# A change to a kernel

A Trainium2 kernel in raw Bass. Each change is traced through the code before it is run; then its result is given, and at the end why.

## The inputs

From the reference program:

~~~python
D_MODEL = 1024
BATCH = 1
SEQ = 512
DEPTH = 2
MIX_WIDTH = D_MODEL
SGU_CHUNK = 128
SGU_WIDTH = MIX_WIDTH // 2
SGU_GROUPS = 4
SGU_GROUP_DIM = SGU_WIDTH // SGU_GROUPS
ATT_WIDTH = MIX_WIDTH - SGU_WIDTH
ATT_HEAD_DIM = 64
ATT_HEADS = ATT_WIDTH // ATT_HEAD_DIM
IDX_HEADS = 4
IDX_HEAD_DIM = 64
TOPK_MAX = 256
ROPE_THETA = 500000.0
ROPE_FRACTION = 4
D_FF = 2816
Q_BLOCK = 128
RMS_EPS = 1e-6
N_MOD = 9
OFF_SGU_U = 0
OFF_SGU_V = OFF_SGU_U + SGU_WIDTH
OFF_Q = OFF_SGU_V + SGU_WIDTH
OFF_K = OFF_Q + ATT_WIDTH
OFF_V = OFF_K + ATT_WIDTH
OFF_IQ = OFF_V + ATT_WIDTH
OFF_IK = OFF_IQ + IDX_HEADS * IDX_HEAD_DIM
OFF_IW = OFF_IK + IDX_HEAD_DIM
PROJ_WIDTH = OFF_IW + IDX_HEADS
DEPTH_2 = 1
MEM_LEN = 256
HEAD_DIM = 64
LRU_WIDTH = D_MODEL // 2
LRU_BLOCKS = 8
LRU_BLOCK_W = LRU_WIDTH // LRU_BLOCKS
CONV_W = 4
LRU_C = 8.0
MOBA_HEADS = 4
MOBA_WIDTH = MOBA_HEADS * HEAD_DIM
MOBA_BLOCK = 256
MOBA_TOPK = 3
Q_CHUNK = 128
MEM_HEADS = 4
MEM_WIDTH = MEM_HEADS * HEAD_DIM
def setup_inputs(seed=0):
    out = dict(first_inputs(seed))
    for name, value in second_inputs(seed + 1).items():
        if name != "x":
            out[name + "_2"] = value
    return out
def setup_inputs(seed=0):
    import zlib
    import numpy as np
    out = dict(_drawn_inputs(seed))
    spreads = {}
    factors = {'ada_b': 2.798,
     'norm_ffn1': 8.0,
     'norm_mix': 5.538,
     'sgu_b': 8.0,
     'norm_ffn2': 8.0,
     'ffn1_norm_2': 6.474,
     'mix_norm_2': 4.797,
     'mem_norm_2': 8.0,
     'lru_conv_b_2': 10.167,
     'lru_a_b_2': 64.0,
     'lru_x_b_2': 45.988,
     'moba_q_norm_2': 27.766,
     'moba_k_norm_2': 24.904,
     'mem_q_norm_2': 8.0,
     'mem_k_norm_2': 8.0,
     'ffn2_norm_2': 21.596}
    for name, (base, spread) in spreads.items():
        noise = np.random.default_rng([zlib.crc32(name.encode()), seed]).standard_normal(out[name].shape)
        drawn = base * np.exp(spread * noise) if base else spread * noise
        out[name] = __import__('jax').numpy.asarray(drawn.astype(out[name].dtype))
    for name, factor in factors.items():
        out[name] = (out[name] * factor).astype(out[name].dtype)
    return out
~~~

## The kernel

This version passes the check below. Parts that the changes do not touch are left out, as marked.

~~~python
import numpy as np
import concourse.bass as bass
from concourse import mybir
from concourse.alu_op_type import AluOpType as ALU
F32 = mybir.dt.float32
F32R = mybir.dt.float32r
I32 = mybir.dt.int32
ACT = mybir.ActivationFunctionType
AX = mybir.AxisListType
P = 128
D = 1024
T = 512
TT = T // P
KD = D // P
DFF = 2816
LAYERS = 2
COLS = 256
FT = DFF // P
FT_A = 12
FT_B = FT - FT_A
UNIT = KD * COLS
UNIT_A = FT_A * COLS
UNIT_B = FT_B * COLS
# ... lines 24 to 26 left out
OUT_UNITS = D // COLS
FFN_UNITS = IN_UNITS + 2 * OUT_UNITS
N_MOD = 9
HD = 64
HEADS = 8
IDX_HEADS = 4
TOPK = T // 4
EPS = 1e-6
# ... lines 35 to 40 left out
L_FFN2 = L_MIX + MIX1_PROJ + OUT_UNITS
# ... lines 42 to 44 left out
S_FFN2 = S_MIX + MIX2_PROJ + OUT_UNITS
# ... lines 46 to 61 left out
def memory(nc):
# ... lines 63 to 72 left out
    m.wraw = at("wraw", 96 * K, [2, UNIT_A])
    m.wH = at("wH", 120 * K, [2, UNIT_A], F32R)
    m.wL = at("wL", 144 * K, [2, UNIT_A], F32R)
    m.mod_big = at("mod_big", 48 * K, [4, 4, D])
# ... lines 77 to 85 left out
    spare = UNIT * 4
    m.other = [at(f"other{j}", 96 * K + j * UNIT_A * 4 + spare, [2, T]) for j in range(2)]
    m.lowA = [at(f"lowA{j}", 120 * K + j * UNIT_A * 4 + spare, [2, T], F32R) for j in range(2)]
    m.lowB = [at(f"lowB{j}", 144 * K + j * UNIT_A * 4 + spare, [2, T], F32R) for j in range(2)]
# ... lines 90 to 92 left out
    m.memkL = at("memkL", 144 * K + UNIT_A * 4 + spare, [2, 256], F32R)
# ... lines 94 to 96 left out
    m.mem = at("mem", 72 * K, [KD, 256])
# ... lines 98 to 111 left out
    m.sq = at("sq", g + 8 * K, [2, T])
    m.acc = at("acc", g + 12 * K, [T])
# ... lines 114 to 126 left out
    m.mod_w = at("mod_w", a, [MOD_SLOTS, D])
    m.c = at("c", a + 8 * K, [D])
# ... lines 129 to 155 left out
    m.warm = small("warm", [P], F32R)
# ... lines 157 to 173 left out
    m.one = m.ones[:, 0:1]
    m.bank = [nc.alloc_psum_tensor(f"bank{i}", [P, 512], F32) for i in range(8)]
# ... lines 176 to 178 left out
def sp_units(sp, m, s, src, u0, n, size):
    with sp.Fori(0, n // 2) as i:
        for j in range(2):
            sp.wait_ge(s.low, u0 + 2 * i + j + 1)
            sp.dma_start(m.wraw[:, j, 0:size], src(2 * i + j)).then_inc(s.full[j], 16)
def sp_unit(sp, m, s, src, u, size):
    sp.wait_ge(s.low, u + 1)
    sp.dma_start(m.wraw[:, u % 2, 0:size], src).then_inc(s.full[u % 2], 16)
def pool_low(pool, nc, m, s, u0, n, size):
    with pool.Fori(0, n // 2) as i:
        for j in range(2):
            pool.wait_ge(s.high, u0 + 2 * i + j + 1)
            nc.gpsimd.tensor_tensor(m.wL[:, j, 0:size], m.wraw[:, j, 0:size], f(m.wH[:, j, 0:size]), ALU.subtract)\
                .then_inc(s.low, 1)
def pool_unit(pool, nc, m, s, j):
    return nc.gpsimd.tensor_tensor(m.wL[:, j, 0:UNIT], m.wraw[:, j, 0:UNIT], f(m.wH[:, j, 0:UNIT]), ALU.subtract)
def act_high(act, nc, m, s, u, j, pair, size):
    act.wait_ge(s.full[j], 16 * (pair + 1))
    act.wait_ge(s.mm, 2 * u + 2)
    nc.scalar.activation(m.wH[:, j, 0:size], m.wraw[:, j, 0:size], ACT.Copy).then_inc(s.high, 1)
def act_next(act, nc, m, s, u, size):
    if size:
        act_high(act, nc, m, s, u + 2, u % 2, (u + 2) // 2, size)
def keep_warm(nc, m, bank, n):
    for _ in range(n):
        nc.tensor.matmul(m.bank[bank][:], m.warm[:], m.warm[:].unsqueeze(1).to_broadcast([P, TT, P]), start=True, stop=True)
# ... lines 205 to 207 left out
    return nc.tensor.matmul(out, a[1], b[0], start=False, stop=last)
def pe_tiles(pe, nc, m, s, u, slot, banks, right, rows, waits=None, by_row=False):
    pe.wait_ge(s.low, u + 3)
    order = [(k, j) for k in range(rows) for j in range(2)] if by_row else [(k, j) for j in range(2) for k in range(rows)]
    for n, (k, j) in enumerate(order):
        if waits and j == 0:
            waits(k)
        at = k * COLS + j * P
        w = m.wH[:, slot, at:at + P], m.wL[:, slot, at:at + P]
        mm = pe_3(nc, banks[j], w, right(k), k == 0, k == rows - 1)
        if k == rows - 1:
            mm.then_inc(s.mm, 1)
def pe_rows(pe, nc, m, s, u, left, outs):
    pe.wait_ge(s.low, u + 3)
    for tt, out in enumerate(outs):
        for k in range(KD):
            hi, lo = left(k)
            w = [x[:, u % 2, k * COLS:(k + 1) * COLS] for x in (m.wH, m.wL)]
            mm = pe_3(nc, out, (hi[:, tt * P:(tt + 1) * P], lo[:, tt * P:(tt + 1) * P]), w, k == 0, k == KD - 1)
# ... lines 227 to 264 stand in the diff
        act.wait_ge(s.var, self.n + 1)
        nc.scalar.activation(m.nr[:, 0:tt], m.nv[:, 0:tt], ACT.Sqrt).then_inc(s.rt, 1)
    def pe_spread(self, pe, nc, m, s):
        pe.wait_ge(s.dg, self.n + 1)
        for tt in range(self.tokens // P):
            mm = nc.tensor.matmul(m.bank[7][:, tt * P:(tt + 1) * P], m.nr[:, tt:tt + 1].to_broadcast([P, P]), m.ident,
                                  start=True, stop=True)
        mm.then_inc(s.spread, 1)
        keep_warm(nc, m, self.warm_bank, self.warm[2])
    def dve_scale(self, dve, nc, m, s, k, scale):
        if k == 0:
            dve.wait_ge(s.spread, self.n + 1)
        if 8 * self.a + k >= 4:
            dve.wait_ge(s.hl, 8 * self.a + k - 3)
        w = self.tokens
        nc.vector.scalar_tensor_tensor(out=m.t[:, k % 4, 0:w], in0=self.src(m)[:, k], scalar=scale(k), in1=m.bank[7][:, 0:w],
                                       op0=ALU.mult, op1=ALU.mult).then_inc(s.tt, 1)
    def dve_low(self, dve, nc, m, s, k, hL, hH, shift):
        dve.wait_ge(s.hh, 8 * self.a + k + 1)
        t = m.t[:, k % 4, 0:self.tokens]
        if shift:
            nc.vector.scalar_tensor_tensor(out=hL, in0=t, scalar=shift(k), in1=f(hH), op0=ALU.add, op1=ALU.subtract)\
                .then_inc(s.hl, 1)
        else:
            nc.vector.tensor_tensor(hL, t, f(hH), ALU.subtract).then_inc(s.hl, 1)
    def dve_apply(self, dve, nc, m, s, hH, hL, scale, shift=None):
        self.dve_scale(dve, nc, m, s, 0, scale)
        self.dve_scale(dve, nc, m, s, 1, scale)
        for k in range(KD):
            self.dve_low(dve, nc, m, s, k, hL(k), hH(k), shift)
            if k + 2 < KD:
                self.dve_scale(dve, nc, m, s, k + 2, scale)
    def act_apply(self, act, nc, m, s, hH, shift=None):
        for k in range(KD):
# ... lines 299 to 305 stand in the diff
    dve.drain()
    nc.vector.scalar_tensor_tensor(out=t, in0=r, scalar=-0.5, in1=r, op0=ALU.mult, op1=ALU.mult)
    dve.drain()
    nc.vector.tensor_tensor(t, t, v, ALU.mult)
    dve.drain()
    return nc.vector.scalar_tensor_tensor(out=r, in0=t, scalar=1.5, in1=r, op0=ALU.add, op1=ALU.mult)
class Ffn:
    def __init__(self, n, u0, y0, norm, after, ahead):
        self.n, self.u0, self.y0, self.norm, self.after, self.ahead = n, u0, y0, norm, after, ahead
        self.ua, self.ub = u0 + IN_A, u0 + IN_A + OUT_UNITS
        self.uc = self.ub + IN_B
        self.f0 = FT * n
    def pe_group(self, pe, nc, m, s, u, f, waits=None):
        h = lambda k: (m.hH[:, k], m.hL[:, k])
        pe.wait_ge(s.silu, f + 2)
        pe_tiles(pe, nc, m, s, u, 0, [m.bank[0][:], m.bank[1][:]], h, KD, waits, by_row=waits is not None)
        pe.wait_ge(s.ufree, f + 2)
        pe_tiles(pe, nc, m, s, u + 1, 1, [m.bank[2][:], m.bank[3][:]], h, KD)
    def pe_out(self, pe, nc, m, s, u, rows, g0, y):
# ... lines 325 to 328 left out
        with pe.Fori(0, OUT_UNITS // 2) as i:
# ... lines 330 to 332 left out
    def pe(self, pe, nc, m, s):
# ... lines 334 to 336 left out
        with pe.Fori(1, IN_A // 2) as i:
            self.pe_group(pe, nc, m, s, self.u0 + 2 * i, self.f0 + 2 * i)
        self.pe_out(pe, nc, m, s, self.ua, FT_A, self.f0, self.y0)
        with pe.Fori(0, IN_B // 2) as i:
            self.pe_group(pe, nc, m, s, self.ub + 2 * i, self.f0 + FT_A + 2 * i)
        self.pe_out(pe, nc, m, s, self.uc, FT_B, self.f0 + FT_A, self.y0 + KD)
    def act_group(self, act, nc, m, s, u, pair, f, size):
        for j in range(2):
            act.wait_ge(s.mm, 4 + 2 * u + j + 1)
            act.wait_ge(s.ufree, f + j + 1)
            nc.scalar.activation(m.sg[:, j], m.bank[j][:], ACT.Silu).then_inc(s.silu, 1)
        act_high(act, nc, m, s, u + 2, 0, pair + 1, size)
        act_high(act, nc, m, s, u + 3, 1, pair + 1, size)
    def act(self, act, nc, m, s):
        for u, n, f, after in ((self.u0, IN_A, self.f0, UNIT_A), (self.ub, IN_B, self.f0 + FT_A, UNIT_B)):
            with act.Fori(0, n // 2 - 1) as i:
                self.act_group(act, nc, m, s, u + 2 * i, u // 2 + i, f + 2 * i, UNIT)
            last = n - 2
            self.act_group(act, nc, m, s, u + last, (u + last) // 2, f + last, after)
# ... lines 356 to 365 stand in the diff
            dve.wait_ge(s.silu, 2 + f0 + j + 1)
            dve.wait_ge(s.mm, 4 + 2 * u + 2 + j + 1)
            nc.vector.tensor_tensor(m.gut[:, j], m.sg[:, j], m.bank[2 + j][:], ALU.mult).then_inc(s.ufree, 1)
            dve.drain()
            nc.vector.tensor_copy(m.guH[:, tile + j], m.gut[:, j])
            dve.drain()
            nc.vector.tensor_tensor(m.guL[:, tile + j], m.gut[:, j], f(m.guH[:, tile + j]), ALU.subtract).then_inc(s.gu, 1)
    def dve(self, dve, nc, m, s, gate, mod=None, half_gate=None):
        if not mod:
            with dve.Fori(0, IN_A // 2) as i:
                self.dve_group(dve, nc, m, s, self.u0 + 2 * i, self.f0 + 2 * i, 2 * i)
        else:
            with dve.Fori(0, IN_A // 4) as i:
                for g in range(2):
                    mod.dve_half(dve, nc, m, s, mod.in_a, i, g)
                    self.dve_group(dve, nc, m, s, self.u0 + 4 * i + 2 * g, self.f0 + 4 * i + 2 * g, 4 * i + 2 * g)
                mod.dve_take(dve, nc, m, mod.in_a + i)
        if half_gate is not None:
            dve_half_gate(dve, nc, m, half_gate)
        dve_update(dve, nc, m, s, self.ua, gate)
        if mod and mod.in_b is not None:
# ... lines 387 to 399 left out
        dve_update(dve, nc, m, s, self.uc, gate, self.after)
    def sp(self, sp, m, s, w_in, w_a, w_b, mod=None):
        def two(u, src, at):
            for j in range(2):
                sp.wait_ge(s.low, u + at + j + 1)
                sp.dma_start(m.wraw[:, j, 0:UNIT], src(at + j)).then_inc(s.full[j], 16)
        def chunks(u, src, n, first, then):
            two(u, src, 0)
            with sp.Fori(0, n - 1) as i:
                two(u, src, 4 * i + 2)
                mod.sp_half(sp, m, s, first, i, 0)
                two(u, src, 4 * i + 4)
                mod.sp_half(sp, m, s, first, i, 1)
            two(u, src, 4 * n - 2)
# ... lines 414 to 416 left out
        if mod:
            chunks(self.u0, w_in, IN_A // 4, mod.in_a, lambda: sp_units(sp, m, s, w_a, self.ua, 2, UNIT_A))
            sp_units(sp, m, s, lambda i: w_a(2 + i), self.ua + 2, OUT_UNITS - 2, UNIT_A)
        else:
            sp_units(sp, m, s, w_in, self.u0, IN_A, UNIT)
            sp_units(sp, m, s, w_a, self.ua, OUT_UNITS, UNIT_A)
        if mod and mod.in_b is not None:
            last = lambda: sp_units(sp, m, s, lambda i: w_in(IN_UNITS - 2 + i), self.uc - 2, 2, UNIT)
            chunks(self.ub, lambda i: w_in(IN_A + i), IN_B // 4, mod.in_b, last)
            sp_units(sp, m, s, w_b, self.uc, 2, UNIT_B)
            mod.sp_half(sp, m, s, mod.in_b, IN_B // 4, 0)
            mod.sp_half(sp, m, s, mod.in_b, IN_B // 4, 1)
            sp_units(sp, m, s, lambda i: w_b(2 + i), self.uc + 2, OUT_UNITS - 2, UNIT_B)
        else:
            sp_units(sp, m, s, lambda i: w_in(IN_A + i), self.ub, IN_B, UNIT)
            sp_units(sp, m, s, w_b, self.uc, OUT_UNITS, UNIT_B)
def dve_half_gate(dve, nc, m, chunk):
    dve.drain()
    nc.vector.tensor_scalar(m.gate[:], m.mod[:, chunk * KD:(chunk + 1) * KD], 0.5, None, ALU.mult)
    dve.drain()
def dve_update(dve, nc, m, s, u, gate, after=None):
    dve.drain()
    for d in range(KD):
# ... lines 440 to 447 stand in the diff
        self.w, self.in_a, self.in_b = w, in_a, in_b
    def sp_half(self, sp, m, s, first, i, g):
        for k in range(4):
            n = KD * first + 4 * g + k
            sp.wait_ge(s.mod_used, KD * i + n + 1)
            sp.dma_start(m.mod_w[:, k % 2], self.w[first + i, 4 * g + k]).then_inc(s.mod_full[k % 2], 16)
    def dve_half(self, dve, nc, m, s, first, i, g):
        dve.drain()
        for k in range(4):
            dve.wait_ge(s.mod_full[k % 2], 16 * (4 * (first + i) + 2 * g + k // 2 + 1))
            mod_sum(nc, m, m.mod_w[:, k % 2], 4 * g + k).then_inc(s.mod_used, 1)
    def dve_take(self, dve, nc, m, c):
        at = c * KD
        dve.drain()
        nc.vector.tensor_tensor(m.mod[:, bass.ds(at + 2 * KD, KD)], m.red[:], m.mod_b[:, bass.ds(at, KD)], ALU.add)
        dve.drain()
def mod_sum(nc, m, w, k):
    return nc.vector.tensor_tensor_reduce(out=w, in0=w, in1=m.c[:], scale=1.0, scalar=0.0, op0=ALU.mult, op1=ALU.add,
                                          accum_out=m.red[:, k:k + 1])
WARM = (2, 1, 1, 0)
class Attention:
    N = TT * HEADS
    def __init__(self, head, value, parts):
        self.head, self.value, self.parts = head, value, parts
# ... lines 472 to 475 left out
    def of(self, n):
        q, k, mask, tiles = self.head(n % HEADS, n // HEADS)
        return q, k, mask, tiles * P, tiles
    def pe(self, pe, nc, m, s):
        def scores(n):
# ... lines 481 to 485 left out
            keep_warm(nc, m, 2 + n % 3, WARM[n // HEADS])
            pe_3(nc, m.bank[2 + n % 3][:, 0:w], q, k, True, True).then_inc(s.sc, 1)
        def turn(n):
            _, _, _, w, tiles = self.of(n)
# ... lines 490 to 492 left out
            for b in range(tiles):
                mm = nc.tensor.transpose(m.bank[5 + n % 3][:, b * P:(b + 1) * P], m.p[:, n % 3, b * P:(b + 1) * P], m.ident)
            mm.then_inc(s.tr, 1)
        def product(n):
            i, h = n // HEADS, n % HEADS
            _, _, _, w, tiles = self.of(n)
# ... lines 499 to 501 left out
            for b in range(tiles):
                mm = nc.tensor.matmul(m.bank[i % 2][:, h * HD:(h + 1) * HD], m.pT[:, n % 3, b * P:(b + 1) * P],
                                      self.value(h, b), start=(b == 0), stop=(b == tiles - 1))
            mm.then_inc(s.av, 1)
        def out(n):
            if n % HEADS == HEADS - 1:
                i = n // HEADS
                pe.wait_ge(s.on, i + 1)
                for d in range(4):
                    mm = nc.tensor.transpose(m.bank[i % 2][:, d * P:(d + 1) * P], m.bn[:, i % 2, d * P:(d + 1) * P], m.ident)
                mm.then_inc(s.bt, 1)
        for n in range(self.N + 4):
            self.steps(n, (0, scores), (1, turn), (2, product), (4, out))
    def dve(self, dve, nc, m, s, premask=None):
        def mask(n):
# ... lines 517 to 522 left out
            nc.vector.tensor_tensor_reduce(out=m.sm[:, n % 3, 0:w], in0=m.bank[2 + n % 3][:, 0:w], in1=mask,
                                           scale=-(HD ** -0.5), scalar=BIG, op0=ALU.add, op1=ALU.min,
# ... lines 525 to 576 left out
class Projections:
    def __init__(self, m, u0, ev0, a):
        self.m, self.u0, self.ev0, self.a = m, u0, ev0, a
# ... lines 580 to 587 left out
    def pe_tiles(self, pe, nc, s, n, waits=None):
        pe_tiles(pe, nc, self.m, s, self.u0 + n, n % 2, self.banks(pe, s, n), self.h, KD, waits,
                 by_row=waits is not None)
    def pe_rows(self, pe, nc, s, n):
        banks = self.banks(pe, s, n)
        outs = [banks[tt // 2][:, (tt % 2) * COLS:(tt % 2 + 1) * COLS] for tt in range(TT)]
        pe_rows(pe, nc, self.m, s, self.u0 + n, self.h, outs)
    def take(self, act, nc, s, n, outs, func=ACT.Copy):
        act_next(act, nc, self.m, s, self.u0 + n, UNIT)
        for j, (out, bank) in enumerate(outs):
            act.wait_ge(s.mm, 4 + 2 * (self.u0 + n) + j + 1)
# ... lines 599 to 605 left out
class Mix1:
    def __init__(self, m, u0, y0, norm, after):
        self.m, self.u0, self.y0, self.norm, self.after = m, u0, y0, norm, after
        self.index = [(i, h) for i in range(1, TT) for h in range(IDX_HEADS)]
        def head(h, i):
            m = self.m
            return ((pair(m.qH, h, i * P, P), low_pair(m.lowA, h, i * P, P)),
                    (pair(m.kH, h, 0, (i + 1) * P), low_pair(m.lowB, h, 0, (i + 1) * P)),
                    m.masks[:, ALIBI_AT[i]:ALIBI_AT[i] + (i + 1) * P], i + 1)
        self.attention = Attention(head, lambda h, b: self.m.v[:, b, h * HD:(h + 1) * HD],
                                   lambda h: 4 + h // 2 + 1)
    def pe(self, pe, nc, m, s):
        u0 = self.u0
        proj = Projections(m, u0, 0, self.norm.a)
        h, tiles, rows = proj.h, (lambda n: proj.pe_tiles(pe, nc, s, n)), (lambda n: proj.pe_rows(pe, nc, s, n))
        proj.pe_tiles(pe, nc, s, 0, lambda k: proj.pe_first(pe, s, k))
        tiles(1)
        pe.wait_ge(s.ev, 2)
        for tt in range(TT):
            mm = nc.tensor.transpose(m.bank[7][:, tt * IDX_HEADS:(tt + 1) * IDX_HEADS], m.rl[0:IDX_HEADS, 0, tt * P:(tt + 1) * P],
                                     m.ident[0:IDX_HEADS, 0:IDX_HEADS])
        mm.then_inc(s.wt, 1)
# ... lines 628 to 638 left out
        tiles(4)
        tiles(5)
        pe.wait_ge(s.sgw, 1)
        pe.wait_ge(s.relu, len(self.index))
        for g in range(4):
            for c in range(TT):
                nc.tensor.matmul(m.bank[4 + g][:, c * P:(c + 1) * P], m.ones[0:1, :], m.sgub[0:1, g], start=True, stop=False)
                mm = nc.tensor.matmul(m.bank[4 + g][:, c * P:(c + 1) * P], m.va[:, c, g * P:(g + 1) * P], m.sguT[:, g],
                                      start=False, stop=True)
            mm.then_inc(s.sgu, 1)
        for n in range(6, 10):
            tiles(n)
# ... lines 651 to 655 left out
        pe_mixed_out(pe, nc, m, s, u0 + MIX1_PROJ, self.y0)
# ... lines 657 to 665 left out
    def act(self, act, nc, m, s):
# ... lines 667 to 692 left out
        act_mixed_out(act, nc, m, s, u0 + MIX1_PROJ, self.after)
    def dve(self, dve, nc, m, s, gate):
        def rotate(x, other, out):
# ... lines 696 to 699 left out
            return nc.vector.tensor_tensor(out, m.ra[:], m.rb[:], ALU.add)
# ... lines 701 to 707 left out
        for n, (i, hh) in enumerate(self.index):
# ... lines 709 to 713 left out
            else:
                nc.vector.scalar_tensor_tensor(out=score[i], in0=m.rl[:, n % 2, 0:(i + 1) * P], scalar=w, in1=score[i],
                                               op0=ALU.mult, op1=ALU.add).then_inc(s.lacc, 1)
# ... lines 717 to 741 left out
        dve_update(dve, nc, m, s, self.u0 + MIX1_PROJ, gate, self.after)
class Mix2:
    SUMS = (6, 7, 0, 1, 2, 3, 4, 5)
    CHAIN = 8
    def __init__(self, m, u0, y0, norm, after):
        self.m, self.u0, self.y0, self.norm, self.after = m, u0, y0, norm, after
        def head(h, i):
            m = self.m
            if h < 4:
                return ((pair(m.qH, h, i * P, P), low_pair(m.lowA, h, i * P, P)),
                        (pair(m.qH, h + 4, 0, (i + 1) * P), low_pair(m.lowA, h + 4, 0, (i + 1) * P)),
                        m.mdh[:, h % 2, 0:(i + 1) * P], i + 1)
            return ((pair(m.cqH, h - 4, i * P, P), pair(m.lowB[0], h - 4, i * P, P)),
                    (pair(m.memkH, h - 4, 0, 256), pair(m.memkL, h - 4, 0, 256)), m.none[:], 2)
        def value(h, b):
            return self.m.mv[:, b, h * HD:(h + 1) * HD] if h < 4 else self.m.memv[:, b, (h - 4) * HD:(h - 3) * HD]
        self.attention = Attention(head, value, lambda h: 3 + h // 2 if h < 4 else 7 + (h - 4) // 2)
# ... lines 759 to 764 left out
    def act_spread(self, act, nc, m, s, r):
        _, tiles, at = self.chain(r)
# ... lines 767 to 770 left out
        nc.scalar.activation(m.rx[:, r % 2, 0:tiles * P].rearrange("p (t e) -> p t e", e=HD),
                             m.hr[:, at:at + 2 * tiles].unsqueeze(2).to_broadcast([P, 2 * tiles, HD]), ACT.Copy)\
# ... lines 773 to 786 left out
    def pe(self, pe, nc, m, s):
        proj = Projections(m, self.u0, 4, self.norm.a)
        proj.pe_tiles(pe, nc, s, 0, lambda k: proj.pe_first(pe, s, k))
        def head_sums(at):
            for n in (at, at + 1):
                _, tiles, col = self.chain(self.SUMS[n])
                pe.wait_ge(s.hsq, n + 1)
                for tt in range(tiles):
                    mm = nc.tensor.matmul(m.bank[4][:, col + 2 * tt:col + 2 * tt + 2], m.hs[:, n % 2, tt * P:(tt + 1) * P],
                                          m.sel, start=True, stop=True)
                mm.then_inc(s.hss, 1)
        def spread(r):
# ... lines 799 to 801 left out
            for tt in range(self.chain(r)[1]):
                mm = nc.tensor.transpose(m.bank[5 + r % 3][:, tt * P:(tt + 1) * P], m.rx[:, r % 2, tt * P:(tt + 1) * P],
                                         m.ident)
            mm.then_inc(s.hx, 1)
# ... lines 806 to 831 left out
        pe_mixed_out(pe, nc, m, s, self.u0 + MIX2_PROJ, self.y0)
    def act(self, act, nc, m, s):
        proj = Projections(m, self.u0, 4, self.norm.a)
        ig = self.input_gate
        def squares(at):
            for n in (at, at + 1):
                x, tiles, _ = self.chain(self.SUMS[n])
                if n >= 2:
                    act.wait_ge(s.hss, n - 1)
                nc.scalar.activation(m.hs[:, n % 2, 0:tiles * P], x, ACT.Square).then_inc(s.hsq, 1)
# ... lines 842 to 887 left out
        act_mixed_out(act, nc, m, s, self.u0 + MIX2_PROJ, self.after)
    def input_gate(self, c):
        return self.m.ig3[:, c] if c < 3 else self.m.ig1[:, 0]
    def dve(self, dve, nc, m, s):
        vec = lambda at: m.vec[:, at:at + 1]
        for c in range(4):
            dve.wait_ge(s.ev, 4 + c + 1)
            nc.vector.tensor_scalar(m.xb[:, c], m.lx[:, c], vec(V_CONVW + 12 + c), vec(V_CONVB + c), ALU.mult, ALU.add)
            for back in range(1, 4):
                dve.drain()
                mm = nc.vector.scalar_tensor_tensor(out=m.xb[:, c, back:], in0=m.lx[:, c, 0:T - back],
                                                    scalar=vec(V_CONVW + 4 * (3 - back) + c), in1=m.xb[:, c, back:],
                                                    op0=ALU.mult, op1=ALU.add)
            mm.then_inc(s.xb, 1)
        for c in range(4):
# ... lines 903 to 906 left out
            nc.vector.scalar_tensor_tensor(out=m.rg[:, c], in0=m.la[:], scalar=1.0, in1=m.rg[:, c], op0=ALU.add,
                                           op1=ALU.mult).then_inc(s.m2, 1)
            if c == 0:
                dve.wait_ge(s.hss, self.CHAIN)
                nc.vector.tensor_scalar(m.hv[:], m.bank[4][:, 0:56], 1.0 / HD, EPS, ALU.mult, ALU.add).then_inc(s.hvar, 1)
        newton(dve, nc, s.hrt, 1, m.hv[:], m.hr[:], m.ht[:]).then_inc(s.hn, 1)
        def normalize(r):
            x, tiles, _ = self.chain(r)
# ... lines 915 to 917 left out
            nc.vector.scalar_tensor_tensor(out=self.normalized(r), in0=x, scalar=vec(V_GAINS + r // 2),
                                           in1=m.bank[5 + r % 3][:, 0:tiles * P], op0=ALU.mult, op1=ALU.mult)\
                .then_inc(s.hq, 1)
        def recur(c):
# ... lines 922 to 928 left out
            nc.vector.tensor_tensor_scan(m.lb[:], m.lx[:, c], m.la[:], 0.0, ALU.mult, ALU.add)
# ... lines 930 to 948 left out
        dve_update(dve, nc, m, s, self.u0 + MIX2_PROJ, lambda d: 1.0, self.after)
    def pool_masks(self, pool, nc, m, s, tiles):
        for i in tiles:
# ... lines 952 to 960 left out
def dve_decay_rates(dve, nc, m, s):
    lam, (size, e, z, z2, minus, rate) = m.vec[:, V_LAM:V_LAM + 4], [m.sp[:, j] for j in range(6)]
    nc.vector.scalar_tensor_tensor(out=size, in0=lam, scalar=-1.0, in1=lam, op0=ALU.mult, op1=ALU.max).then_inc(s.lam, 1)
    dve.wait_ge(s.elam, 1)
    nc.vector.tensor_scalar(z, e, 2.0, None, ALU.add)
# ... lines 966 to 972 left out
    for n in range(15, 0, -2):
# ... lines 974 to 976 left out
        nc.vector.tensor_scalar(rate, rate, 1.0 / n, None, ALU.add)
    nc.vector.tensor_scalar(size, lam, -1.0, 0.0, ALU.mult, ALU.max)
    dve.drain()
    nc.vector.scalar_tensor_tensor(out=rate, in0=rate, scalar=2.0, in1=z, op0=ALU.mult, op1=ALU.mult)
    dve.drain()
    nc.vector.tensor_tensor(rate, rate, size, ALU.add)
    dve.drain()
    nc.vector.tensor_scalar(minus, rate, -8.0, None, ALU.mult)
    nc.vector.tensor_scalar(rate, rate, 8.0, None, ALU.mult).then_inc(s.c8, 1)
def sp_swap(sp, others, x, tiles, sem):
    half = HD // 8
    for lo in (0, HD):
        for e in range(2):
            to, of = lo + half * e, lo + half * (1 - e)
            for j, other in enumerate(others):
                n = min(tiles - 2 * j, tiles // len(others) + tiles % 2)
                sp.dma_start(other[to:to + half, 0:n], x[of:of + half, 2 * j:2 * j + n]).then_inc(sem, 16)
def pe_mixed_out(pe, nc, m, s, u, y0):
    pe.wait_ge(s.cl, TT)
    cat = lambda k: (m.guH[:, k], m.guL[:, k])
# ... lines 997 to 1007 stand in the diff
    def new(name):
        s.all.append(nc.alloc_semaphore(f"{tag}_{name}"))
        return s.all[-1]
    s.full = [new("full0"), new("full1")]
    s.high = new("high")
    s.low = new("low")
    s.mm = new("mm")
    s.silu = new("silu")
    s.ufree = new("ufree")
    s.gu = new("gu")
    s.y = new("y")
    s.sq = new("sq")
    s.acc = new("acc")
    s.ss = new("ss")
    s.var = new("var")
    s.rt = new("rt")
    s.dg = new("dg")
    s.spread = new("spread")
    s.tt = new("tt")
# ... lines 1027 to 1058 left out
    else:
# ... lines 1060 to 1062 left out
        s.mem = new("mem")
# ... lines 1064 to 1071 left out
        s.mult = new("mult")
# ... lines 1073 to 1083 left out
def setup_block(nc, m, a):
# ... lines 1085 to 1089 left out
    s.sq = nc.alloc_semaphore("i_sq")
    s.acc = nc.alloc_semaphore("i_acc")
    first = Norm(None, 0, None)
# ... lines 1093 to 1096 left out
    with nc.Block() as block:
# ... lines 1098 to 1108 left out
        def _(dve):
# ... lines 1110 to 1113 left out
            nc.vector.tensor_copy(m.warm[:], m.ident)
# ... lines 1115 to 1118 left out
            nc.vector.tensor_scalar(m.turn[:], m.ang[:], float(1 / (2 * np.pi)), MAGIC, ALU.mult, ALU.add)
            dve.drain()
            nc.vector.tensor_scalar(m.turn[:], m.turn[:], -MAGIC, None, ALU.add)
            for part in TWO_PI_PARTS:
                dve.drain()
                nc.vector.scalar_tensor_tensor(out=m.ang[:], in0=m.turn[:], scalar=-part, in1=m.ang[:], op0=ALU.mult, op1=ALU.add)
# ... lines 1125 to 1129 left out
            for d in range(KD):
                first.dve_add(dve, nc, m, s, d)
            dve.wait_ge(s.sil, 1)
            dve.wait_ge(s.bias, 16)
            for c in range(2):
                dve.drain()
                for k in range(KD):
                    if k % 4 == 0:
                        dve.wait_ge(s.big[2 * c + k // 4], 16)
                    mod_sum(nc, m, m.mod_big[:, 2 * c + k // 4, k % 4], k)
                dve.drain()
                at = (N_MOD - 2 + c) * KD
                nc.vector.tensor_tensor(m.mod[:, at + 2 * KD:at + 3 * KD], m.red[:], m.mod_b[:, at:at + KD], ALU.add)
        @block.scalar
        def _(act):
            act.wait_ge(s.c, 16)
            nc.scalar.activation(m.c[:], m.c[:], ACT.Silu).then_inc(s.sil, 1)
            act.wait_ge(s.ms, 1)
            act.wait_ge(s.ang, 1)
            nc.scalar.activation(m.sin[:], m.ang[:], ACT.Sin)
            nc.scalar.activation(m.cos[:], m.turn[:], ACT.Sin, scale=-1.0, bias=m.halfpi[:])
            act.wait_ge(s.cx, 16)
# ... lines 1152 to 1158 stand in the diff
    ffn2 = Ffn(1, L_FFN2, 3 * KD, norms[2], norms[3], 0)
    mod1, mod2 = Modulation(a["ada_w"][l], 0, 3), Modulation(a["ada_w"][l], 6, None)
    hH, hL = (lambda k: m.hH[:, k]), (lambda k: m.hL[:, k])
    shift = lambda chunk: (lambda k: m.mod[:, chunk * KD + k:chunk * KD + k + 1])
    scale = lambda k: m.A[:, k:k + 1]
    gate = lambda d: m.gate[:, d:d + 1]
    def dve_scale_of(dve, n):
        dve.drain()
        at = (3 * n + 1) * KD
        nc.vector.scalar_tensor_tensor(out=m.A[:], in0=m.mod[:, at:at + KD], scalar=1.0, in1=m.gains[:, n * KD:(n + 1) * KD],
                                       op0=ALU.add, op1=ALU.mult)
        dve.drain()
    with nc.Block() as block:
        @block.sync
        def _(sp):
            w_in = lambda g: (lambda i: a["ffn_in"][(2 * l + g) * IN_UNITS + i])
            w_a = lambda g: (lambda i: a["ffn_out_a"][(2 * l + g) * OUT_UNITS + i])
            w_b = lambda g: (lambda i: a["ffn_out_b"][(2 * l + g) * OUT_UNITS + i])
            sp.dma_start(m.mod_b[:], a["ada_b"][l]).then_inc(s.par, 16)
            sp.dma_start(m.gains[:], a["gains"][l]).then_inc(s.par, 16)
            ffn1.sp(sp, m, s, w_in(0), w_a(0), w_b(0), mod1)
            sp_units(sp, m, s, lambda i: a["mix"][l, i], L_MIX, 2, UNIT)
# ... lines 1181 to 1184 left out
            unit = lambda n: sp_unit(sp, m, s, a["mix"][l, n], L_MIX + n, UNIT)
# ... lines 1186 to 1190 left out
            sp_units(sp, m, s, lambda i: a["mix"][l, 4 + i], L_MIX + 4, 6, UNIT)
# ... lines 1192 to 1200 left out
            sp_units(sp, m, s, lambda i: a["mix"][l, MIX1_PROJ + i], L_MIX + MIX1_PROJ, OUT_UNITS, UNIT)
            ffn2.sp(sp, m, s, w_in(1), w_a(1), w_b(1), mod2)
        @block.gpsimd
        def _(pool):
            pool.sem_inc(s.low, 2)
            runs = lambda x: ((x.u0, IN_A, UNIT), (x.ua, OUT_UNITS, UNIT_A), (x.ub, IN_B, UNIT), (x.uc, OUT_UNITS, UNIT_B))
            for run in runs(ffn1):
                pool_low(pool, nc, m, s, *run)
            pool.wait_ge(s.low, L_MIX + 2)
            nc.gpsimd.memset(m.other[0][:], 0.0)
            nc.gpsimd.memset(m.other[1][:], 0.0).then_inc(s.clear, 1)
            pool_low(pool, nc, m, s, L_MIX, 4, UNIT)
            pool.wait_ge(s.par, 80)
            nc.gpsimd.affine_select(out=m.sguT[:], in_=m.sguT[:], pattern=[[0, 4], [1, P]], compare_op=ALU.is_ge, fill=0.0,
                                    base=0, channel_multiplier=-1).then_inc(s.sgw, 1)
            pool_low(pool, nc, m, s, L_MIX + 4, MIX1_PROJ - 4, UNIT)
            mix.pool_parts(pool, nc, m, s)
            pool_low(pool, nc, m, s, L_MIX + MIX1_PROJ, OUT_UNITS, UNIT)
            for run in runs(ffn2):
                pool_low(pool, nc, m, s, *run)
        @block.scalar
        def _(act):
            act.sem_inc(s.silu, 2)
            norms[0].act_sqrt(act, nc, m, s)
            act_high(act, nc, m, s, 0, 0, 0, UNIT)
# ... lines 1226 to 1235 stand in the diff
            ffn2.act(act, nc, m, s)
        @block.vector
        def _(dve):
            dve.sem_inc(s.ufree, 2)
            dve.sem_inc(s.y, 4)
            dve.sem_inc(s.mod_used, MOD_SLOTS)
            nc.vector.tensor_copy(m.mod[:, 0:2 * KD], m.mod[:, N_MOD * KD:(N_MOD + 2) * KD])
            dve.wait_ge(s.par, 32)
            dve_scale_of(dve, 0)
            norms[0].dve_rsqrt(dve, nc, m, s)
            norms[0].dve_apply(dve, nc, m, s, hH, hL, scale, shift(0))
            ffn1.dve(dve, nc, m, s, gate, mod1, half_gate=2)
            dve_scale_of(dve, 1)
            norms[1].dve_rsqrt(dve, nc, m, s)
            norms[1].dve_apply(dve, nc, m, s, hH, hL, scale, shift(3))
            mix.dve(dve, nc, m, s, lambda d: m.mod[:, 5 * KD + d:5 * KD + d + 1])
            dve_scale_of(dve, 2)
            norms[2].dve_rsqrt(dve, nc, m, s)
            norms[2].dve_apply(dve, nc, m, s, hH, hL, scale, shift(6))
            dve.wait_ge(s.csil, 1)
            ffn2.dve(dve, nc, m, s, gate, mod2, half_gate=8)
        @block.tensor
        def _(pe):
            pe.sem_inc(s.mm, 4)
            norms[0].pe_sum(pe, nc, m, s)
            norms[0].pe_spread(pe, nc, m, s)
            ffn1.pe(pe, nc, m, s)
            norms[1].pe_sum(pe, nc, m, s)
            norms[1].pe_spread(pe, nc, m, s)
            mix.pe(pe, nc, m, s)
            norms[2].pe_sum(pe, nc, m, s)
            norms[2].pe_spread(pe, nc, m, s)
            ffn2.pe(pe, nc, m, s)
    with nc.Block() as block:
        @block.gpsimd
        def _(pool):
# ... lines 1272 to 1279 stand in the diff
    hH, hL = (lambda k: m.hH[:, k]), (lambda k: m.hL[:, k])
    halves = lambda t: t.rearrange("p a (b n) -> p (a b) n", b=2)
    memH, memL = halves(m.guH[:, 0:4]), halves(m.guL[:, 4:8])
    gain = lambda at: (lambda k: m.vec[:, at + k:at + k + 1])
    half = lambda d: 0.5
    with nc.Block() as block:
        @block.sync
        def _(sp):
            w_in = lambda g: (lambda i: a["ffn_in"][(2 * LAYERS + g) * IN_UNITS + i])
            w_a = lambda g: (lambda i: a["ffn_out_a"][(2 * LAYERS + g) * OUT_UNITS + i])
            w_b = lambda g: (lambda i: a["ffn_out_b"][(2 * LAYERS + g) * OUT_UNITS + i])
            sp.dma_start(m.vec[:], a["vec"]).then_inc(s.vec, 16)
            sp_unit(sp, m, s, a["mem_kv"][0], 0, UNIT)
            sp_unit(sp, m, s, a["mem_kv"][1], 1, UNIT)
            sp.dma_start(m.mem[:], a["mem"]).then_inc(s.mem, 16)
            sp.dma_start(m.masks[:], a["alibi"]).then_inc(s.dist, 16)
            ffn1.sp(sp, m, s, w_in(0), w_a(0), w_b(0))
            sp_units(sp, m, s, lambda i: a["mix_2"][i], S_MIX, 2, UNIT)
            sp.wait_ge(s.y, 4 + 3 * KD)
            sp.dma_start(m.gatew[:], a["gate_w"]).then_inc(s.gw, 16)
            sp_units(sp, m, s, lambda i: a["mix_2"][2 + i], S_MIX + 2, MIX2_PROJ + OUT_UNITS - 2, UNIT)
# ... lines 1301 to 1306 left out
        def _(pool):
            pool.sem_inc(s.low, 2)
            nc.gpsimd.memset(m.none[:], 0.0)
            runs = lambda x: ((x.u0, IN_A, UNIT), (x.ua, OUT_UNITS, UNIT_A), (x.ub, IN_B, UNIT), (x.uc, OUT_UNITS, UNIT_B))
            pool_low(pool, nc, m, s, 0, MEM_UNITS, UNIT)
            for run in runs(ffn1):
                pool_low(pool, nc, m, s, *run)
            pool_low(pool, nc, m, s, S_MIX, MIX2_PROJ, UNIT)
# ... lines 1315 to 1321 left out
            pool_low(pool, nc, m, s, S_MIX + MIX2_PROJ + 2, OUT_UNITS - 2, UNIT)
# ... lines 1323 to 1325 left out
        def _(act):
            act.sem_inc(s.silu, 2)
            act.wait_ge(s.vec, 16)
            norms[0].act_sqrt(act, nc, m, s)
            act.wait_ge(s.mem, 16)
            for d in range(KD):
                norms[1].act_square(act, nc, m, s, d)
            act_high(act, nc, m, s, 0, 0, 0, UNIT)
            act_high(act, nc, m, s, 1, 1, 0, UNIT)
            norms[1].act_sqrt(act, nc, m, s)
            norms[1].act_apply(act, nc, m, s, lambda k: memH[:, k])
            for d in range(KD):
                norms[2].act_square(act, nc, m, s, d)
            for n, t in enumerate((m.memk, m.memv)):
                act_next(act, nc, m, s, n, UNIT)
                for j in range(2):
                    act.wait_ge(s.mm, 4 + 2 * n + j + 1)
                    nc.scalar.activation(t[:, j], m.bank[2 * n + j][:, 0:256], ACT.Copy).then_inc(s.ev, 1)
            norms[2].act_sqrt(act, nc, m, s)
            norms[2].act_apply(act, nc, m, s, hH)
# ... lines 1346 to 1355 stand in the diff
        def _(dve):
            dve.sem_inc(s.ufree, 2)
            dve.sem_inc(s.y, 4)
            norms[0].dve_rsqrt(dve, nc, m, s)
            dve.wait_ge(s.vec, 16)
            dve.wait_ge(s.spread, 1)
            for d in range(KD):
                nc.vector.scalar_tensor_tensor(out=m.x[:, d], in0=m.x[:, d], scalar=m.vec[:, V_FINAL + d:V_FINAL + d + 1],
                                               in1=m.bank[7][:], op0=ALU.mult, op1=ALU.mult).then_inc(s.y, 1)
            for d in range(KD):
                norms[1].dve_add(dve, nc, m, s, d)
            norms[1].dve_rsqrt(dve, nc, m, s)
            norms[1].dve_apply(dve, nc, m, s, lambda k: memH[:, k], lambda k: memL[:, k], gain(V_MEM))
            for n in (2, 3, 4):
                if n == 2:
                    for d in range(KD):
                        norms[n].dve_add(dve, nc, m, s, d)
                norms[n].dve_rsqrt(dve, nc, m, s)
                norms[n].dve_apply(dve, nc, m, s, hH, hL, gain({2: V_FFN1, 3: V_MIX, 4: V_FFN2}[n]))
# ... lines 1375 to 1382 left out
        def _(pe):
            pe.sem_inc(s.mm, 4)
# ... lines 1385 to 1387 left out
            mem = lambda k: (memH[:, k], memL[:, k])
            pe_tiles(pe, nc, m, s, 0, 0, [m.bank[0][:, 0:256], m.bank[1][:, 0:256]], mem, KD,
                     lambda k: pe.wait_ge(s.hl, k + 1), by_row=True)
            pe_rows(pe, nc, m, s, 1, mem, [m.bank[2][:, 0:256], m.bank[3][:, 0:256]])
# ... lines 1392 to 1424 left out
def ffn_units(w_in, w_out):
    pairs = [units(w_in[:, :DFF]), units(w_in[:, DFF:])]
    both = np.stack(pairs, axis=1).reshape(IN_UNITS, P, UNIT)
    return both, units(w_out[:FT_A * P]), units(w_out[FT_A * P:])
def mix1_units(w_in, w_out):
    sgu = D // 2
# ... lines 1431 to 1433 left out
    first = np.concatenate([ik, ik, iw, np.zeros((D, COLS - 132), w_in.dtype)], axis=1)
# ... lines 1435 to 1465 left out
def lay_out(v):
# ... lines 1467 to 1475 left out
    return {
        "x": tiles_of(v["x"][0].T),
        "c": v["c"].reshape(1, D),
        "positions": v["positions"].reshape(1, T),
        "constants": cst, "causal": causal, "alibi": alibi,
        "ada_w": in_order_of_use(v["ada_w"].transpose(0, 2, 1).reshape(LAYERS, N_MOD, KD, P, D)),
# ... lines 1482 to 1490 left out
        "mem": tiles_of(v["mem_2"][0].T),
# ... lines 1492 to 1496 left out
def kernel(**inputs):
# ... lines 1498 to 1509 left out
    return np.ascontiguousarray(got.transpose(1, 0, 2).reshape(D, T).T).reshape(1, T, D)
~~~

## The check

Each version is built for the chip and then run in the instruction-level simulator with its race detector on. The run must end, and the outputs must be finite and agree with the reference within bounds. A version can fail by a data race, a semaphore race, a deadlock, NaN or inf, wrong values, a read of memory that it has not written, or a refusal by the build. The simulator fills memory that was never written with NaN and refuses most reads of bytes that still belong to an earlier tile.

## Change 1, to the kernel above

~~~diff
--- before.py
+++ after.py
@@ -227,38 +227,49 @@
         if tt % (len(outs) // 2) == len(outs) // 2 - 1:
             mm.then_inc(s.mm, 1)
 class Norm:
-    def __init__(self, n, q, a, y0=None, tokens=T, src=None, warm=(0, 8, 9), warm_bank=2):
+    ADDS = 6
+    def __init__(self, n, q, a, y0=None, tokens=T, src=None, warm=(0, 6, 4), warm_bank=2):
         self.warm, self.warm_bank = warm, warm_bank
         self.n, self.q, self.a, self.y0, self.tokens, self.src = n, q, a, y0, tokens, src or (lambda m: m.x)
     def act_square(self, act, nc, m, s, d):
         if self.y0 is not None:
             act.wait_ge(s.y, 4 + self.y0 + d + 1)
         if d >= 3:
-            act.wait_ge(s.acc, 7 * self.q + d - 2)
+            act.wait_ge(s.acc, self.ADDS * self.q + d - 2)
         x = self.src(m)[:, d]
         out = m.acc[:, 0:self.tokens] if d == 0 else m.sq[:, d % 2, 0:self.tokens]
         nc.scalar.activation(out, x, ACT.Square).then_inc(s.sq, 1)
     def dve_add(self, dve, nc, m, s, d):
-        if d == 0:
+        if not 1 <= d <= self.ADDS:
             return
         dve.wait_ge(s.sq, 8 * self.q + d + 1)
         dve.drain()
         w = self.tokens
         nc.vector.tensor_tensor(m.acc[:, 0:w], m.acc[:, 0:w], m.sq[:, d % 2, 0:w], ALU.add).then_inc(s.acc, 1)
     def pe_sum(self, pe, nc, m, s):
+        tiles = self.tokens // P
         keep_warm(nc, m, self.warm_bank, self.warm[0])
         if self.q is not None:
-            pe.wait_ge(s.acc, 7 * self.q + 7)
-        for tt in range(self.tokens // P):
+            pe.wait_ge(s.acc, self.ADDS * (self.q + 1))
+        for tt in range(tiles):
             mm = nc.tensor.matmul(m.bank[6][:, tt:tt + 1], m.acc[:, tt * P:(tt + 1) * P], m.one, start=True, stop=True)
+        mm.then_inc(s.ss, 1)
+        if self.q is not None:
+            pe.wait_ge(s.sq, 8 * self.q + 8)
+        for tt in range(tiles):
+            mm = nc.tensor.matmul(m.bank[5][:, tt:tt + 1], m.sq[:, 1, tt * P:(tt + 1) * P], m.one, start=True, stop=True)
         mm.then_inc(s.ss, 1)
         keep_warm(nc, m, self.warm_bank, self.warm[1])
     def dve_rsqrt(self, dve, nc, m, s):
         tt = self.tokens // P
         v, r, t = m.nv[:, 0:tt], m.nr[:, 0:tt], m.nt[:, 0:tt]
-        dve.wait_ge(s.ss, self.n + 1)
+        dve.wait_ge(s.ss, 2 * self.n + 1)
         dve.drain()
-        nc.vector.tensor_scalar(v, m.bank[6][:, 0:tt], 1.0 / D, EPS, ALU.mult, ALU.add).then_inc(s.var, 1)
+        nc.vector.tensor_scalar(t, m.bank[6][:, 0:tt], 1.0 / D, EPS, ALU.mult, ALU.add)
+        dve.drain()
+        dve.wait_ge(s.ss, 2 * self.n + 2)
+        nc.vector.scalar_tensor_tensor(out=v, in0=m.bank[5][:, 0:tt], scalar=1.0 / D, in1=t, op0=ALU.mult, op1=ALU.add)\
+            .then_inc(s.var, 1)
         newton(dve, nc, s.rt, self.n + 1, v, r, t).then_inc(s.dg, 1)
     def act_sqrt(self, act, nc, m, s):
         tt = self.tokens // P
@@ -299,7 +310,6 @@
             act.wait_ge(s.tt, 8 * self.a + k + 1)
             t = m.t[:, k % 4, 0:self.tokens]
             nc.scalar.activation(hH(k), t, ACT.Identity, bias=shift(k) if shift else m.zero[:]).then_inc(s.hh, 1)
-BETWEEN = (22, 9, 12)
 def newton(dve, nc, roots, count, v, r, t):
     dve.wait_ge(roots, count)
     nc.vector.reciprocal(r, r)
@@ -356,10 +366,10 @@
             out = u + n
             for q in range(OUT_UNITS):
                 size = after if q < OUT_UNITS - 2 else (UNIT if after == UNIT_A else self.ahead)
-                act_next(act, nc, m, s, out + q, size)
-                if after == UNIT_B and self.after:
-                    self.after.act_square(act, nc, m, s, 2 * q)
-                    self.after.act_square(act, nc, m, s, 2 * q + 1)
+                if after == UNIT_A or not self.after:
+                    act_next(act, nc, m, s, out + q, size)
+                else:
+                    act_squares(act, nc, m, s, self.after, q, out + q, size)
     def dve_group(self, dve, nc, m, s, u, f0, tile):
         for j in range(2):
             dve.drain()
@@ -440,8 +450,7 @@
         dve.wait_ge(s.mm, 4 + 2 * u + d + 1)
         nc.vector.scalar_tensor_tensor(out=m.x[:, d], in0=m.bank[4 + d % 4][:], scalar=gate(d), in1=m.x[:, d],
                                        op0=ALU.mult, op1=ALU.add).then_inc(s.y, 1)
-        if after and d % 2:
-            after.dve_add(dve, nc, m, s, d - 1)
+        if after:
             after.dve_add(dve, nc, m, s, d)
 class Modulation:
     def __init__(self, w, in_a, in_b):
@@ -997,11 +1006,15 @@
     for q in range(OUT_UNITS):
         pe.wait_ge(s.y, y0 + 2 * q + 2)
         pe_tiles(pe, nc, m, s, u + q, q % 2, [m.bank[4 + 2 * (q % 2)][:], m.bank[5 + 2 * (q % 2)][:]], cat, KD)
+def act_squares(act, nc, m, s, after, q, u, size):
+    after.act_square(act, nc, m, s, 2 * q)
+    after.act_square(act, nc, m, s, 2 * q + 1)
+    if q == OUT_UNITS - 1 and after.n is not None:
+        after.act_sqrt(act, nc, m, s)
+    act_next(act, nc, m, s, u, size)
 def act_mixed_out(act, nc, m, s, u, after):
     for q in range(OUT_UNITS):
-        act_next(act, nc, m, s, u + q, UNIT)
-        after.act_square(act, nc, m, s, 2 * q)
-        after.act_square(act, nc, m, s, 2 * q + 1)
+        act_squares(act, nc, m, s, after, q, u + q, UNIT)
 def signals(nc, tag, first):
     s = Signals()
     s.all = []
@@ -1152,7 +1165,7 @@
             for d in range(KD):
                 first.act_square(act, nc, m, s, d)
 def layer_block(nc, m, s, a, l):
-    norms = [Norm(0, None, 0), Norm(1, 0, 1, y0=KD, warm=BETWEEN), Norm(2, 1, 2, y0=2 * KD, warm=BETWEEN),
+    norms = [Norm(0, None, 0), Norm(1, 0, 1, y0=KD), Norm(2, 1, 2, y0=2 * KD),
              Norm(None, 2, None, y0=4 * KD)]
     ffn1 = Ffn(0, L_FFN1, 0, norms[0], norms[1], UNIT)
     mix = Mix1(m, L_MIX, 2 * KD, norms[1], norms[2])
@@ -1226,10 +1239,8 @@
             act_high(act, nc, m, s, 1, 1, 0, UNIT)
             norms[0].act_apply(act, nc, m, s, hH, shift(0))
             ffn1.act(act, nc, m, s)
-            norms[1].act_sqrt(act, nc, m, s)
             norms[1].act_apply(act, nc, m, s, hH, shift(3))
             mix.act(act, nc, m, s)
-            norms[2].act_sqrt(act, nc, m, s)
             norms[2].act_apply(act, nc, m, s, hH, shift(6))
             act.wait_ge(s.crow, 16)
             nc.scalar.activation(m.c[:], m.c[:], ACT.Silu).then_inc(s.csil, 1)
@@ -1272,8 +1283,8 @@
             for x in s.all:
                 pool.sem_clear(x)
 def second_block(nc, m, s, a):
-    norms = [Norm(0, None, None), Norm(1, 0, 0, tokens=256, src=lambda m: m.mem), Norm(2, 1, 1, y0=0, warm_bank=5),
-             Norm(3, 2, 2, y0=2 * KD, warm=BETWEEN), Norm(4, 3, 3, y0=3 * KD, warm=BETWEEN)]
+    norms = [Norm(0, None, None), Norm(1, 0, 0, tokens=256, src=lambda m: m.mem), Norm(2, 1, 1, y0=0, warm_bank=4),
+             Norm(3, 2, 2, y0=2 * KD), Norm(4, 3, 3, y0=3 * KD)]
     ffn1 = Ffn(0, S_FFN1, KD, norms[2], norms[3], UNIT)
     mix = Mix2(m, S_MIX, 3 * KD, norms[3], norms[4])
     ffn2 = Ffn(1, S_FFN2, 4 * KD, norms[4], None, 0)
@@ -1346,10 +1357,8 @@
             act.wait_ge(s.lam, 1)
             nc.scalar.activation(m.sp[:, 1], m.sp[:, 0], ACT.Exp, scale=-1.0).then_inc(s.elam, 1)
             ffn1.act(act, nc, m, s)
-            norms[3].act_sqrt(act, nc, m, s)
             norms[3].act_apply(act, nc, m, s, hH)
             mix.act(act, nc, m, s)
-            norms[4].act_sqrt(act, nc, m, s)
             norms[4].act_apply(act, nc, m, s, hH)
             ffn2.act(act, nc, m, s)
         @block.vector
~~~

### Trace

1. The hunks in order.
 - `Norm`: `ADDS = 6` replaces seven adds. `dve_add` skips d=0 and d=7. `pe_sum` adds a second matmul group, from `m.sq[:, 1]` into bank 5, with a second `s.ss` increment. `dve_rsqrt` combines banks 6 and 5 through `m.nt`. The warm counts change to (0, 6, 4).
 - `BETWEEN` is removed.
 - `Ffn.act`: the squares move ahead of `act_next`, through `act_squares`.
 - `dve_update`: one `dve_add` per d.
 - `act_squares` is new; on the last q it also runs `act_sqrt`, then `act_next`. `act_mixed_out` uses it.
 - Layer and second block: the `warm=BETWEEN` arguments are gone, four standalone `act_sqrt` calls are removed, and norms[2] of the second block gets `warm_bank=4`.

2. Square slots. Square 0 goes to `acc`, square d to `sq[d % 2]`. Square 3 waits `s.acc >= 6q+1`, which is add 1, the reader of slot 1. Square 4 waits for 6q+2, add 2. Square 7 waits for 6q+5, add 5. Add d waits `s.sq >= 8q+d+1`. For q=1, square 3 waits 7 and add 1 of that norm is the seventh increment. The counts agree, and each semaphore has one incrementing engine.

3. Is the last square summed exactly once? Adds 1 to 6 fold into `acc`, and square 7 stays in `sq[:, 1]`. PE waits `s.acc >= 6*(q+1)` for the first group and `s.sq >= 8*q+8` for the second. All eight squares are covered: six folded onto square 0, one read directly.

4. Could the next norm overwrite `acc` or `sq` while PE still reads them? In the second block ACT runs `norms[0].act_sqrt` before the squares of `mem`. That waits for `s.var`, which DVE raises only after `s.ss >= 2*n+2`, the completion of the second group. `norms[1].act_sqrt` likewise precedes the squares of norms[2]. For norms[3] and norms[4], and in the layers, the preceding norm's `act_sqrt` is earlier on the ACT queue too. The new reader of `sq` is ordered before every later writer.

5. Norms with `q=None` read `acc` and `sq[:, 1]` left by the preceding block. The setup block's `first` and the layer's `Norm(None, 2, None, ...)` both run all eight squares, so `sq[:, 1]` holds square 7 at the end of each block. Could something overwrite it first? `sq` sits at `g + 8 * K`, 4 KiB, directly below `acc`, which already had to survive. The weight buffers occupy 96K to 168K and `mod_big` 48K to 112K; setup's `mod_sum` writes only there and into `red`. Several other addresses are left out, so aliases of those 4 KiB, for instance `m.none`, cannot be excluded; no printed line shows one.

6. `s.ss` counts. Each `pe_sum` now gives two increments on PE. For n=0 DVE waits 1 then 2, for n=1 it waits 3 then 4, for n=4 it waits 9 then 10. PE cannot reach the next `pe_sum` before `pe_spread` passes `s.dg`, which follows both waits. `s.var`, `s.rt` and `s.dg` still rise once per norm.

7. Bank conflicts. DVE reads bank 6 after the first `ss` while PE writes bank 5; the Trainium skill's PSUM page says different banks do not collide. DVE reads bank 5 after the second `ss` while PE warms bank 2, or bank 4 for norms[2] of the second block. That bank 4 has no reader then: the memory projections use banks 0 to 3, which ACT may still be reading. The old value 5 would now meet the DVE read, and the diff has moved it.

8. Early start of `pe_sum`. It can now begin while DVE still does update 7. That update reads `m.bank[4 + 7 % 4]`, bank 7. Bank 6 was read by update 6, and add 6 comes after it behind a `dve.drain()`, so `acc` at 6(q+1) implies that read is complete. Bank 5 was read by update 5, earlier still. Bank 7 is rewritten by `pe_spread` only after `s.dg`, on DVE after update 7. No overlap remains.

9. Does the reordering on ACT close a cycle? At q=0, squares 0 and 1 need updates 0 and 1, which need unit `out` from PE; its weights came from an `act_high` in the last `act_group`. At q=1 the weights of `out+1` came from that same group. At q=2 unit `out+2` comes from `act_next(out)`, already issued. At q=3 it comes from `act_next(out+1)`. DVE alternates update d and add d; add d needs square d, which needs only update d and add d-2. PE needs y0+2q+2, satisfied by updates of two units earlier. No trip waits on a later item.

10. The last trip runs `act_sqrt` before `act_next(out+3)`. It needs `var`, so both PE sums and the DVE lines ahead of `dve_rsqrt`. PE goes from its last out unit to `pe_sum`, which needs no new weights. DVE goes from `dve_update` to `dve_scale_of`, which works from `m.mod` and `m.gains`, then `dve_rsqrt`. The half-done modulation loads are fed by SP ahead of `uc+2`; the DVE lines for that phase are left out, but SP's last halves wait on `s.mod_used`, and the units that SP waits for just ahead of them are ones whose highs were issued in the groups. No cycle appears.

11. Are square roots neither lost nor doubled? ffn1 issues norms[1] and mix issues norms[2]; in the second block ffn1 issues norms[3] and mix norms[4]. The layer's final norm has `n is None`, so it issues none. ffn2 of the second block has `after` None and takes plain `act_next`. Each removed call has one replacement.

12. New DVE code. `t` is written, then `dve.drain()`, then `scalar_tensor_tensor` reads bank 5 as in0 and `t` as in1: one PSUM tensor input, as the PSUM page requires, and a drain for the read-after-write. `1/D` multiplies each half and EPS enters once. `newton` reuses `t` only after `s.rt`, which follows `s.var` from the instruction reading it. The new matmuls write [128, 1] fp32 with `start=True, stop=True` into disjoint columns of bank 5; a later start clears only bits, so finished columns keep their data.

13. Forecast: the riskiest new access is PE's read of `m.sq[:, 1]`. It is closed before by `pe.wait_ge(s.sq, 8 * self.q + 8)` and after by the wait on `2 * self.n + 2` that gates `s.var`. The remaining doubt is an alias in the unseen memory lines across a block boundary. The version should pass.

Verdict before the run: it passes the check (chance of passing: 88 in 100).

### Result

The version passed the check. It also gave the right result on a Trainium2 chip.

## Why change 1 passed

A near version failed with a data race:

~~~text
PsumBankConflict: PSUM bank conflict (core 0): Activation READ(bank2) and the earlier PE WRITE(bank2) both use PSUM bank 2, partitions 0-31, and nothing orders them: the earlier instruction is PE instruction #9286 and engine Activation is only synchronized with PE instructions through #9274.
Prior Instruction I-8992 :  PE Matmult out=[dt.float32@bank2_set:[[512, 128], [1, 512]]] in=[dt.float32r@m_warm_126_set:[[128, 128], [0, 4], [1, 128]], dt.float32r@m_warm_126_set:[[128, 128], [1, 128]]] start_tensor_calc=True stop_tensor_calc=True tile_size=(128, 128) tile_position=(0, 0) 
[cut]
~~~

From that version to this one:

~~~diff
--- before.py
+++ after.py
@@ -229,6 +229,6 @@
 class Norm:
     ADDS = 6
-    def __init__(self, n, q, a, y0=None, tokens=T, src=None, warm=(0, 6, 4)):
-        self.warm = warm
+    def __init__(self, n, q, a, y0=None, tokens=T, src=None, warm=(0, 6, 4), warm_bank=2):
+        self.warm, self.warm_bank = warm, warm_bank
         self.n, self.q, self.a, self.y0, self.tokens, self.src = n, q, a, y0, tokens, src or (lambda m: m.x)
     def act_square(self, act, nc, m, s, d):
@@ -249,5 +249,5 @@
     def pe_sum(self, pe, nc, m, s):
         tiles = self.tokens // P
-        keep_warm(nc, m, 2, self.warm[0])
+        keep_warm(nc, m, self.warm_bank, self.warm[0])
         if self.q is not None:
             pe.wait_ge(s.acc, self.ADDS * (self.q + 1))
@@ -260,5 +260,5 @@
             mm = nc.tensor.matmul(m.bank[5][:, tt:tt + 1], m.sq[:, 1, tt * P:(tt + 1) * P], m.one, start=True, stop=True)
         mm.then_inc(s.ss, 1)
-        keep_warm(nc, m, 2, self.warm[1])
+        keep_warm(nc, m, self.warm_bank, self.warm[1])
     def dve_rsqrt(self, dve, nc, m, s):
         tt = self.tokens // P
@@ -282,5 +282,5 @@
                                   start=True, stop=True)
         mm.then_inc(s.spread, 1)
-        keep_warm(nc, m, 2, self.warm[2])
+        keep_warm(nc, m, self.warm_bank, self.warm[2])
     def dve_scale(self, dve, nc, m, s, k, scale):
         if k == 0:
@@ -1284,5 +1284,5 @@
                 pool.sem_clear(x)
 def second_block(nc, m, s, a):
-    norms = [Norm(0, None, None), Norm(1, 0, 0, tokens=256, src=lambda m: m.mem), Norm(2, 1, 1, y0=0),
+    norms = [Norm(0, None, None), Norm(1, 0, 0, tokens=256, src=lambda m: m.mem), Norm(2, 1, 1, y0=0, warm_bank=4),
              Norm(3, 2, 2, y0=2 * KD), Norm(4, 3, 3, y0=3 * KD)]
     ffn1 = Ffn(0, S_FFN1, KD, norms[2], norms[3], UNIT)
~~~

The place most easily broken is the warming matmuls of norms[2] in the second block. ACT issues that norm's eight squares before the copies `nc.scalar.activation(t[:, j], m.bank[2 * n + j][:, 0:256], ACT.Copy)`, and for n = 1, j = 0 the copy reads bank 2. `pe_sum` waits only on `s.acc` and `s.sq`, so its `keep_warm(nc, m, self.warm_bank, self.warm[1])` can run before that copy.

The near version wrote `keep_warm(nc, m, 2, self.warm[1])`. Its message names an ACT read and an earlier PE write of bank 2, the write fed by `m_warm`. The reader is likely the memv copy; the message does not print it.

Here `warm_bank=4` moves the warming to a bank the memory projections (0 to 3) do not use. Bank 5, the old choice, now holds the second partial sum, which DVE reads.

The deciding rule is the message's: two engines on one bank and the same partitions must be ordered. The Trainium skill's PSUM page says the same per bank and quadrant, and that the chip raises an error. The warming in `pe_spread` is safe in any bank but 7, because `s.dg` follows ACT's `act_sqrt`, queued after the copies.

The trace in hindsight. The forecast was right. Step 7 decided it: bank 4 "has no reader then", with banks 0 to 3 possibly still being read by ACT, and the old bank 5 ruled out. Steps 9 and 10 rested partly on left-out lines: the body of `pe_out` and the modulation part of `Ffn.dve`. Step 5 left open an alias over `sq` across a block boundary. The result settles these doubts as far as the check and the reported chip run go; no deadlock and no wrong value appeared.

To carry over. When filler matmuls or a partial sum change PSUM banks, list every engine still reading the target bank and find the wait that puts each read before the new write. An earlier place on another engine's queue orders nothing unless the writer waits, directly or through other engines, for that read or for a compute instruction or drain behind it.
